# A change to a kernel

A Trainium2 kernel in Tile for eight cores. Each change is traced through the code before it is run; then its result is given, and at the end why.

## The inputs

From the reference program:

~~~python
D_MODEL = 2048
BATCH = 1
SEQ = 256
DEPTH = 1
GRID_W = 64
GM_GROUPS = 8
GM_HEAD = 128
GM_WIDTH = GM_GROUPS * GM_HEAD
CHUNK = 128
NA_HEADS = 16
NA_HEAD_DIM = 64
NA_WIDTH = NA_HEADS * NA_HEAD_DIM
NA_KR = 8
NA_KC = 16
N_BRANCH = 2
IN_COLS = 2 * GM_WIDTH + 3 * NA_WIDTH + N_BRANCH * D_MODEL
D_FF = 5504
CONV_W = 3
RMS_EPS = 1e-6
LN_EPS = 1e-5
NEG_INF = -1e30
kernel_name = "hybrid_gmlp_natten_convffn_encoder"
_drawn_inputs = setup_float32
def setup_float32(seed: int = 0) -> dict:
    key = jax.random.key(0)
    ks = jax.random.split(key, 17)
    f32 = jnp.float32
    n = lambda k, s: jax.random.normal(k, s, f32)
    return {
        "x": n(ks[0], (BATCH, SEQ, D_MODEL)),
        "norm_mix": 1.0 + 0.1 * n(ks[1], (DEPTH, D_MODEL)),
        "w_in": n(ks[2], (DEPTH, D_MODEL, IN_COLS)) * D_MODEL ** -0.5,
        "gm_ln_g": 1.0 + 0.1 * n(ks[3], (DEPTH, GM_WIDTH)),
        "gm_ln_b": 0.01 * n(ks[4], (DEPTH, GM_WIDTH)),
        "gm_w_s": n(ks[5], (DEPTH, GM_GROUPS, CHUNK, CHUNK)) * CHUNK ** -0.5,
        "gm_b_s": 1.0 + 0.1 * n(ks[6], (DEPTH, GM_GROUPS, CHUNK)),
        "na_rpb": 0.5 * n(ks[7], (DEPTH, NA_HEADS, 2 * NA_KR - 1, 2 * NA_KC - 1)),
        "w_branch": n(ks[8], (DEPTH, GM_WIDTH + NA_WIDTH, D_MODEL)) * GM_WIDTH ** -0.5,
        "w_out": n(ks[9], (DEPTH, D_MODEL, D_MODEL)) * D_MODEL ** -0.5,
        "norm_ffn": 1.0 + 0.1 * n(ks[10], (DEPTH, D_MODEL)),
        "w_up": n(ks[11], (DEPTH, D_MODEL, 2 * D_FF)) * D_MODEL ** -0.5,
        "conv_k": n(ks[12], (DEPTH, CONV_W, 2 * D_FF)) * CONV_W ** -0.5,
        "conv_b": 0.01 * n(ks[13], (DEPTH, 2 * D_FF)),
        "w_down": n(ks[14], (DEPTH, D_FF, D_MODEL)) * D_FF ** -0.5,
        "norm_final": 1.0 + 0.1 * n(ks[15], (D_MODEL,)),
    }
def setup_float32(seed=0):
    import zlib
    import numpy as np
    out = dict(_drawn_inputs(seed))
    spreads = {}
    factors = {'gm_ln_b': 8.0, 'conv_b': 8.0}
    for name, (base, spread) in spreads.items():
        noise = np.random.default_rng([zlib.crc32(name.encode()), seed]).standard_normal(out[name].shape)
        drawn = base * np.exp(spread * noise) if base else spread * noise
        out[name] = __import__('jax').numpy.asarray(drawn.astype(out[name].dtype))
    for name, factor in factors.items():
        out[name] = (out[name] * factor).astype(out[name].dtype)
    return out
def setup_inputs():
    return {k: jnp.asarray(v).astype(jnp.bfloat16) for k, v in setup_float32(0).items()}
~~~

## The kernel

This version passes the check below. Parts that the changes do not touch are left out, as marked.

~~~python
import numpy as np
from concourse import mybir, bass
BF = mybir.dt.bfloat16
F32 = mybir.dt.float32
ACT = mybir.ActivationFunctionType
ALU = mybir.AluOpType
AX = mybir.AxisListType
ALL = ("core_a", "core_b", "hbm")
GROUPS = [list(range(8))]
D = 2048
KT = 16
FF = 5504
FC = 688
NEG = -1e30
def input_shard_spec():
    return {
        "gm_ln_g": (None, ALL),
        "gm_ln_b": (None, ALL),
        "gm_w_s": (None, ALL, None, None),
        "gm_b_s": (None, ALL, None),
        "na_rpb": (None, ALL, None, None),
        "w_branch": (None, None, ALL),
        "w_out": (None, None, ALL),
        "norm_ffn": (None, ALL),
        "w_down": (None, None, ALL),
        "norm_final": (ALL,),
    }
def _constants():
    eye = np.eye(128, dtype=np.float32)
    rev = np.zeros((128, 128), dtype=np.float32)
    mask = np.zeros((128, 64), dtype=np.float32)
    for p in range(128):
        c = 63 - (p % 64)
        rev[p, (p // 64) * 64 + c] = 1.0
# ... lines 35 to 41 stand in the diff
    x = ins["x"][0]
    w_in = ins["w_in"][0]
    w_up = ins["w_up"][0]
    conv_k = ins["conv_k"][0]
    conv_b = ins["conv_b"]
    const_d = nc.inline_tensor(_constants().astype(mybir.dt.np(BF)))
    with tc.sbuf_pool(name="wts", bufs=1) as wts, \
            tc.sbuf_pool(name="per", bufs=1) as per, \
            tc.sbuf_pool(name="rot", bufs=2) as rot, \
            tc.psum_pool(name="ps", bufs=1) as ps, tc.manual_schedule():
        early_cm = tc.sbuf_pool(name="early", bufs=1)
        early = early_cm.__enter__()
        def big(shape, dt=F32, name="big"):
# ... lines 55 to 70 stand in the diff
        ident2 = per.tile([128, 128], BF, name="ident2")
        ones_f = per.tile([128, 128], F32, name="ones_f")
        ones_b = per.tile([128, 1], BF, name="ones_b")
        onesr = per.tile([1, 128], BF, name="onesr")
        neghalf = per.tile([128, 2], F32, name="neghalf")
        vecn = per.tile([19, 128], BF, name="vecn")
        vec = per.tile([128, 19], F32, name="vec")
        xn = early.tile([128, 2, D], BF, name="xn")
        xT = early.tile([128, KT, 256], BF, name="xT")
        xs = per.tile([128, 2, 256], BF, name="xs")
        bias = per.tile([128, 2, 6, 64], BF, name="bias")
        wsn = per.tile([128, 128], BF, name="wsn")
        wsT = per.tile([128, 128], BF, name="wsT")
        lnb = per.tile([128, 128], BF, name="lnb")
        bsr = per.tile([1, 128], BF, name="bsr")
        gfin = per.tile([128, 256], BF, name="gfin")
        ckn = per.tile([44, 128], BF, name="ckn")
        ck = per.tile([128, 44], F32, name="ck")
        st_all = per.tile([128, 8, 2, 6], F32, name="st_all")
        y_all = [per.tile([128, 8, 256], BF, name="y_all%d" % b) for b in range(2)]
        m_all = [per.tile([128, 8, 2, 128], BF, name="m_all%d" % a) for a in range(2)]
        h_all = [per.tile([128, 8, 2, 128], BF, name="h_all%d" % a) for a in range(2)]
        q_all = [per.tile([128, 8, 1], F32, name="q_all%d" % a) for a in range(2)]
        window = []
        stream = []
        small_loads = []
        held = []
        SYNC = mybir.DependencyInfo(mybir.DependencyClass.Sync, mybir.DependencyReason.DATA)
        def pump(n, depth=4):
            for _ in range(min(n, len(stream))):
                o_, i_ = stream.pop(0)
                ins_ = nc.sync.dma_start(out=o_, in_=i_).ins
                if len(window) >= depth:
                    tc.add_manual_dep(ins_, window[-depth].name, SYNC, reason="pace")
                while held:
                    tc.add_manual_dep(ins_, held.pop().name, SYNC, reason="behind the send")
                window.append(ins_)
                if small_loads:
                    o_, i_ = small_loads.pop(0)
                    nc.sync.dma_start(out=o_, in_=i_)
        nc.scalar.dma_start(out=vecn[0:16, :], in_=ins["norm_mix"][0].rearrange("(k p) -> k p", p=128))
        nc.scalar.dma_start(out=cst[:], in_=const_d[:])
        nc.scalar.dma_start(out=vecn[16:18, :], in_=ins["norm_ffn"][0].rearrange("(k p) -> k p", p=128))
        nc.scalar.dma_start(out=vecn[18:19, :], in_=ins["gm_ln_g"][:, :])
        for hf in range(2):
            for a in range(2):
                nc.sync.dma_start(out=xn[:, a, hf * 1024:(hf + 1) * 1024],
                                  in_=x[a * 128:(a + 1) * 128, hf * 1024:(hf + 1) * 1024])
        pid = nc.sync.partition_id()
        w_in_v = w_in.rearrange("(k p) f -> p k f", p=128)
        w_up_v = w_up.rearrange("(k p) f -> p k f", p=128)
        wbr_v = ins["w_branch"][0].rearrange("(b r p) f -> p b r f", p=128, r=8)
        wout_v = ins["w_out"][0].rearrange("(k p) f -> p k f", p=128)
        w_down = ins["w_down"][0]
        wd_r = w_down.rearrange("(r q) f -> r q f", r=8)
        def load_in(t, off, width):
            for i in range(0, KT, 4):
                stream.append((t[:, i:i + 4], w_in_v[:, i:i + 4, bass.ds(pid * width + off, width)]))
        def load_br(b):
# ... lines 130 to 140 stand in the diff
        stream.append((xs[:], x.rearrange("(a p) f -> p a f", p=128)[:, :, bass.ds(pid * 256, 256)]))
        for i in range(4):
            stream.append((wout[:, i * 4:(i + 1) * 4], wout_v[:, i * 4:(i + 1) * 4]))
        for w, off, n, nk in ((wu0, 0, 256, 4), (wu1, 256, 432, 2)):
# ... lines 145 to 154 stand in the diff
        pump(6)
        small_loads += [(wsn[:], ins["gm_w_s"][0, 0]),
                        (lnb[:], ins["gm_ln_b"][0:1, :].broadcast_to([128, 128])),
                        (bsr[:], ins["gm_b_s"][0])]
# ... lines 159 to 179 stand in the diff
            for j in range(2):
                for a in range(2):
                    nc.tensor.transpose(tp[:, j, a * 128:(a + 1) * 128],
                                        xn[:, a, (k + j) * 128:(k + j + 1) * 128], identb)
            return tp
        def xevac(k, tp):
            if k % 4 == 0:
                nc.vector.tensor_tensor(xT[:, k:k + 2, :], tp[:],
                                        vec[:, k:k + 2].unsqueeze(2).broadcast_to([128, 2, 256]), ALU.mult)
            else:
                for j in range(2):
                    nc.scalar.activation(xT[:, k + j, :], tp[:, j], ACT.Copy, scale=vec[:, k + j:k + j + 1])
        vps = small([128, 16], BF, name="vps")
        nc.tensor.transpose(vps[:], vecn[0:16, :], identb[0:16, 0:16])
        nc.vector.tensor_copy(vec[:, 0:16], vps[:])
        for k in range(0, KT, 2):
            xevac(k, xpose(k))
        square(0)
        square(1)
        nc.vector.tensor_tensor(rs[:], ss[:, :, 0], ss[:, :, 1], ALU.add)
        nc.vector.tensor_scalar(rs[:], rs[:], 1.0 / D, 1e-6, ALU.mult, ALU.add)
        nc.gpsimd.tensor_tensor(rs[:], rs[:], neghalf[:], ALU.pow)
        nc.vector.tensor_scalar(ident2[:], cst[:, 0:128], 2.0, None, ALU.mult)
        def bcast_rows(dst, cols):
            diag = rot.tile([128, 2, 128], F32, name="diag")
            for a in range(2):
                nc.vector.tensor_scalar(diag[:, a], cst[:, 0:128], cols[:, a:a + 1], None, ALU.mult)
            bp = small([128, 256], name="bp")
            nc.tensor.matmul(bp[:], lhsT=ones_f[:], rhs=diag[:].rearrange("p a t -> p (a t)"), start=True, stop=True)
            nc.vector.tensor_copy(dst, bp[:])
# ... lines 210 to 223 stand in the diff
                    pump(after)
            return send
        with cc_ctx as cc:
            send = sender(cc)
            def nat(w):
                p = big([128, 2, 128], name="nat")
                for a in range(2):
                    for k in range(KT):
                        nc.tensor.matmul(p[:, a], lhsT=xT[:, k, a * 128:(a + 1) * 128], rhs=w[:, k],
                                         start=k == 0, stop=k == KT - 1)
                return p
            def tr(w, lo, hi):
                p = big([128, 256], name="tr")
                for k in range(KT):
                    nc.tensor.matmul(p[:hi - lo], lhsT=w[:, k, lo:hi], rhs=xT[:, k, :], start=k == 0, stop=k == KT - 1)
                return p
            vgp = nat(wp["vg"])
            vg = per.tile([128, 2, 128], F32, name="vg")
            st = per.tile([128, 2, 6], F32, name="st")
            for a in range(2):
                nc.scalar.activation(vg[:, a], vgp[:, a], ACT.Gelu_apprx_tanh, scale=rs[:, a:a + 1])
            for a in range(2):
                nc.vector.bn_stats(st[:, a], vg[:, a])
            send(st_all[:], st[:])
            th = per.tile([128, 2, 2, 2, 128], BF, name="th")
            def gate_out(gp, dst, rb):
# ... lines 250 to 295 stand in the diff
            gadd = per.tile([128, 128], F32, name="gadd")
            nc.vector.tensor_copy(gadd[:], addp[:])
# ... lines 298 to 343 stand in the diff
                        nc.tensor.matmul(gbp[a][:, m], lhsT=wg["gb"][:, k, m * 128:(m + 1) * 128],
                                         rhs=xT[:, k, a * 128:(a + 1) * 128], start=k == 0, stop=k == KT - 1)
            def gate_b_out(a):
                gt = rot.tile([128, 2, 128], F32, name="gt")
                nc.vector.tensor_tensor(gt[:], gbp[a][:],
                                        rbc[:, a * 128:(a + 1) * 128].unsqueeze(1).broadcast_to([128, 2, 128]),
                                        ALU.mult)
                nc.scalar.activation(th[:, a, 1], gt[:], ACT.Tanh, scale=0.5)
            gbp = [big([128, 2, 128], name="gbp") for a in range(2)]
            for g in range(2):
                off = g * FF
                small_loads.extend([
                    (ckn[g * 15:g * 15 + 15, :],
                     conv_k[:, bass.ds(pid * FC + off, 640)].rearrange("t (m c) -> t m c", c=128)),
                    (ckn[30:33, g * 64:g * 64 + 48], conv_k[:, bass.ds(pid * FC + off + 640, 48)]),
                    (ckn[33 + g * 5:38 + g * 5, :],
                     conv_b[0, bass.ds(pid * FC + off, 640)].rearrange("(m c) -> m c", c=128)),
                    (ckn[43:44, g * 64:g * 64 + 48], conv_b[:, bass.ds(pid * FC + off + 640, 48)])])
            small_loads.append((gfin[:], ins["norm_final"][:].unsqueeze(0).broadcast_to([128, 256])))
            def branch(a, b):
                bp = big([128, 2, 128], name="brp")
                for m in range(2):
                    for r in range(8):
                        nc.tensor.matmul(bp[:, m], lhsT=wbr[:, b, r, m * 128:(m + 1) * 128],
                                         rhs=y_all[b][:, r, a * 128:(a + 1) * 128], start=r == 0, stop=r == 7)
                mg = rot.tile([128, 2, 128], F32, name="mg%d" % b)
                nc.vector.scalar_tensor_tensor(mg[:].rearrange("p m t -> p (m t)"),
# ... lines 371 to 376 stand in the diff
                for h in range(2):
                    for kt in range(2):
                        nc.tensor.transpose(pt[:, h, kt], pe_[:, 2 * t + h, kt * 128:(kt + 1) * 128], identb)
                pT = rot.tile([128, 2, 2, 128], BF, name="pT")
                nc.vector.tensor_copy(pT[:], pt[:])
                pTs.append(pT)
            mga = [branch(0, 0)]
            for t in range(2):
                op = small([128, 128], name="op")
                for h in range(2):
                    hs = slice(h * 64, (h + 1) * 64)
                    for kt in range(2):
# ... lines 389 to 398 stand in the diff
                    gate_b(1, [0, 1])
                    gate_b_out(1)
                mgb = branch(a, 1)
                nc.vector.tensor_tensor(msend[a][:], mga[a][:], mgb[:], ALU.add)
# ... lines 403 to 408 stand in the diff
            hg = per.tile([128, 2], F32, name="hg")
            nc.vector.tensor_scalar(hg[:], vec[:, 16:18], 0.5, None, ALU.mult)
            r2 = per.tile([128, 256], F32, name="r2")
            def qsum(a):
                qps = small([128, 1], name="qps")
                for m in range(2):
                    nc.tensor.matmul(qps[:], lhsT=sqx[a][:, m], rhs=ones_b[:], start=m == 0, stop=m == 1)
                qs = rot.tile([128, 1], F32, name="qs")
                nc.vector.tensor_copy(qs[:], qps[:])
                send(q_all[a][:], qs[:], "R p f -> S p R f", after=(None, 100)[a])
            for a in range(2):
                ts_ = slice(a * 128, (a + 1) * 128)
                xp = big([128, 2, 128], name="xp")
                for m in range(2):
                    ms = slice(m * 128, (m + 1) * 128)
                    nc.tensor.matmul(xp[:, m], lhsT=xs[:, a, ms], rhs=ident2[:], start=True, stop=False)
                    for k in range(KT):
                        nc.tensor.matmul(xp[:, m], lhsT=wout[:, k, ms], rhs=m_all[a][:, k // 2, k % 2],
                                         start=False, stop=k == KT - 1)
                nc.scalar.activation(hsend[a][:, 0], xp[:, 0], ACT.Copy, scale=hg[:, 0:1])
                nc.vector.tensor_scalar(hsend[a][:, 1], xp[:, 1], hg[:, 1:2], None, ALU.mult)
                if a == 1:
                    qsum(0)
                send(h_all[a][:], hsend[a][:], after=(3, None)[a])
                nc.scalar.activation(sqx[a][:], xp[:], ACT.Square, scale=0.5)
                nc.vector.tensor_scalar(x2[:, :, ts_], xp[:], 0.5, None, ALU.mult)
            def up_mm(dst, w, a, ks=range(KT)):
                for k in ks:
                    nc.tensor.matmul(dst, lhsT=w(k), rhs=h_all[a][:, k // 2, k % 2], start=k == 0, stop=k == KT - 1)
            def wslice(j, g):
                w = (wu0, wu0, wu1, wu1, wu1)[j]
                lo = (0, 128, 0, 128, 256)[j]
                return lambda k: w[:, k, g, lo:lo + 128]
            pair_ps = {j: big([128, 2, 256], name="upp") for j in range(2)}
            def up_half(j, g, a):
                up_mm(pair_ps[j][:, g, a * 128:(a + 1) * 128], wslice(j, g), a)
            up_mm(pair_ps[0][:, 0, 0:128], wslice(0, 0), 0, range(0, 8))
            qsum(1)
            up_mm(pair_ps[0][:, 0, 0:128], wslice(0, 0), 0, range(8, KT))
# ... lines 448 to 459 stand in the diff
                            shared_outs=[t[:] for t in [*a_all, a_tail, *f_all, *r_all]], sems=12)
        send = sender(cc2.__enter__())
        def row_rstd(dst, src_all):
            tmp = rot.tile([128, 8], F32, name="tmp")
            nc.vector.tensor_scalar(tmp[:], src_all[:].rearrange("p r f -> p (r f)"), 1.0 / D, 1e-6 / 8, ALU.mult,
                                    ALU.add)
            nc.vector.tensor_reduce(dst, tmp[:], AX.X, ALU.add)
            nc.gpsimd.tensor_tensor(dst, dst, neghalf[:, 0:1], ALU.pow)
        ckp = small([128, 44], BF, name="ckp")
        nc.tensor.transpose(ckp[:], ckn[:], identb[0:44, 0:44])
        nc.vector.tensor_copy(ck[:], ckp[:])
        sbuf = [late.tile([128, 2, 258], F32, name="s%d" % i) for i in range(3)]
        for s in sbuf:
            nc.vector.memset(s[:, :, 0:1], 0.0)
            nc.vector.memset(s[:, :, 257:258], 0.0)
        def conv_mid(c, s, g, cols):
            nc.scalar.activation(c, s[:, g, 1:257], ACT.Identity, bias=ck[:, cols[3]:cols[3] + 1],
                                 scale=ck[:, cols[1]:cols[1] + 1])
        def conv_sides(c, s, g, cols):
            for i, lo in ((0, 0), (2, 2)):
                nc.vector.scalar_tensor_tensor(c, s[:, g, lo:lo + 256], ck[:, cols[i]:cols[i] + 1], c,
                                               ALU.mult, ALU.add)
        up_half(0, 1, 0)
        up_half(0, 1, 1)
        rr_ = per.tile([128, 2], F32, name="rr_")
        for a in range(2):
            row_rstd(rr_[:, a:a + 1], q_all[a])
        bcast_rows(r2[:], rr_)
        up_half(1, 1, 0)
        up_half(1, 1, 1)
        def cols(j, g):
            return [g * 15 + j, g * 15 + 5 + j, g * 15 + 10 + j, 33 + g * 5 + j]
        def start_pair(j):
            s = sbuf[j % 3]
            nc.vector.tensor_tensor(s[:, :, 1:257], pair_ps[j][:], r2[:].unsqueeze(1).broadcast_to([128, 2, 256]),
                                    ALU.mult)
            c = lrot.tile([128, 2, 256], F32, name="c")
            for g in range(2):
                conv_mid(c[:, g], s, g, cols(j, g))
            return c
        def finish_pair(j, c):
            for g in range(2):
                conv_sides(c[:, g], sbuf[j % 3], g, cols(j, g))
            tt = lrot.tile([128, 256], F32, name="tt")
            nc.scalar.activation(tt[:], c[:, 0], ACT.Silu)
            asend = lrot.tile([128, 256], BF, name="asend")
            nc.gpsimd.tensor_tensor(asend[:], tt[:], c[:, 1], ALU.mult)
            send(a_all[j][:], asend[:], "R p f -> S p R f")
        c0 = start_pair(0)
        c1 = start_pair(1)
        finish_pair(0, c0)
        finish_pair(1, c1)
        for j in range(2, 5):
            pair_ps[j] = big([128, 2, 256], name="upp")
        for j in range(2, 5):
            up_half(j, 0, 0)
            up_half(j, 0, 1)
        for j in range(2, 5):
            up_half(j, 1, 0)
            up_half(j, 1, 1)
        for g in range(2):
            nc.vector.tensor_copy(wmx[:, :, g * 64:g * 64 + 48], wu1[:, :, g, 384:432])
        mp_ = big([128, 256], name="mixp")
        for a in range(2):
            up_mm(mp_[:, a * 128:(a + 1) * 128], lambda k: wmx[:, k], a)
        c2 = start_pair(2)
        c3 = start_pair(3)
        finish_pair(2, c2)
        c4 = start_pair(4)
        finish_pair(3, c3)
        s = sbuf[2]
        nc.vector.tensor_tensor(s[:, 0, 1:257], mp_[:], r2[:], ALU.mult)
        cm = lrot.tile([128, 2, 256], F32, name="c")
        mcols = [30, 31, 32, 43]
        conv_mid(cm[:, 0], s, 0, mcols)
        finish_pair(4, c4)
        conv_sides(cm[:, 0], s, 0, mcols)
        cv = lrot.tile([48, 256], F32, name="cv")
        nc.scalar.copy(cv[:], cm[64:112, 0])
        ttm = lrot.tile([128, 256], F32, name="tt")
        nc.scalar.activation(ttm[0:48], cm[0:48, 0], ACT.Silu)
        tsend = per.tile([48, 256], BF, name="tsend")
        nc.vector.tensor_tensor(tsend[:], ttm[0:48], cv[:], ALU.mult)
        for i in range(3):
            send(a_tail[:, i], tsend[i * 16:(i + 1) * 16, :], "R p f -> S (R p) f")
        dps = [big([128, 256], name="dp") for a in range(2)]
        def dn_mm(a, r, j):
            nc.tensor.matmul(dps[a][:], lhsT=a_all[j][:, r, a * 128:(a + 1) * 128], rhs=wdm[:, r, j], start=False,
                             stop=False, skip_group_check=True)
        def dn(a, js):
            ts_ = slice(a * 128, (a + 1) * 128)
            for j in js:
                if j == "res":
                    for m in range(2):
                        nc.tensor.matmul(dps[a][:, m * 128:(m + 1) * 128], lhsT=x2[:, m, ts_], rhs=identb,
                                         start=m == 0, stop=False, skip_group_check=True)
                elif j == "tail":
                    for i in range(3):
                        nc.tensor.matmul(dps[a][:], lhsT=a_tail[:, i, ts_], rhs=wdt[:, i], start=False,
                                         stop=i == 2, skip_group_check=True)
# ... lines 560 to 563 left out
        fss = [rot.tile([128, 1], F32, name="fss") for a in range(2)]
        def dn_out(a):
            fq = lrot.tile([128, 256], BF, name="fq")
            nc.scalar.activation(fq[:], dps[a][:], ACT.Square, accum_out=fss[a][:])
            nc.vector.tensor_tensor(fs[a][:], dps[a][:], gfin[:], ALU.mult)
            send(r_all[a][:], fss[a][:], "R p f -> S p R f")
            send(f_all[a][:], fs[a][:], "R p f -> S p R f", after=0)
        outs_ = [lrot.tile([128, 8, 256], BF, name="o") for a in range(2)]
        def dn_store_scale(a):
            rf = rot.tile([128, 1], F32, name="rf")
            row_rstd(rf[:], r_all[a])
            nc.vector.tensor_scalar(outs_[a][:, 0:5], f_all[a][:, 0:5], rf[:, 0:1], None, ALU.mult)
            nc.scalar.activation(outs_[a][:, 5:8], f_all[a][:, 5:8], ACT.Copy, scale=rf[:, 0:1])
        def dn_store(a):
            for lo, hi in ((0, 5), (5, 8)):
# ... lines 579 to 581 left out
                if a == 0:
                    tc.add_manual_dep(d.ins, held[-1].name, SYNC, reason="behind the last send")
# ... lines 584 to 599 left out
        late_cm.__exit__(None, None, None)
~~~

## The check

Each version is built for the chip and then run in the instruction-level simulator with its race detector on. The run must end, and the outputs must be finite and agree with the reference within bounds. A version can fail by a data race, a semaphore race, a deadlock, NaN or inf, wrong values, a read of memory that it has not written, or a refusal by the build. The simulator fills memory that was never written with NaN and refuses most reads of bytes that still belong to an earlier tile. Tile gives a tile its slot at its first write; tiles of one tag take their slots in the order in which the code first writes them, while other ready work may be reordered; a deadlock over slots is found when the kernel is built. The race detector takes semaphore waits and drains, with what follows from them, as order. Queue order serves between TensorE's matmuls and transposes, except in the row-tile case below; on another engine it does not order a compute instruction's write after an earlier compute instruction's read, whatever the distance. It also counts as data races, when nothing orders them, two engines on one PSUM bank and 32-partition quadrant, reads included; two matmuls from different row tiles of one tiling mode into one bank and quadrant; and two Pool instructions in which different Q7 cores both read or both write the same 16 partitions, the cores being counted from each operand's start partition. A wait on an engine's compute instruction covers its earlier compute instructions. Most reads of SBUF or PSUM bytes last written under another tensor's name are refused, padding included.

## Change 1, to the kernel above

~~~diff
--- before.py
+++ after.py
@@ -35,7 +35,9 @@
         lo = min(max(c - 8, 0), 48)
         mask[p, :] = NEG
         mask[p, lo:lo + 16] = 0.0
-    return np.concatenate([eye, rev, mask], axis=1)
+    scale = np.ones((128, 8), dtype=np.float32)
+    scale[:, 2:4] = 0.125
+    return np.concatenate([eye, rev, mask, scale], axis=1)
 def kernel(tc, ins, outs):
     nc = tc.nc
     out = outs[0][0]
@@ -55,16 +57,17 @@
             return ps.tile(shape, dt, name=name, tag="big", bufs=6)
         def small(shape, dt=F32, name="sm"):
             return ps.tile(shape, dt, name=name, tag="small", bufs=2)
-        wp = {n: early.tile([128, KT, 128], BF, name="w_" + n) for n in ("vg", "q", "k", "va", "u")}
+        wp = {n: early.tile([128, KT, 128], BF, name="w_" + n) for n in ("vg",)}
+        w4 = early.tile([128, KT, 512], BF, name="w_4")
+        asnd = early.tile([128, 8, 256], BF, name="asnd")
+        arcv = per.tile([128, 8, 256], BF, name="arcv")
         wg = {n: early.tile([128, KT, 256], BF, name="w_" + n) for n in ("ga", "gb")}
         wbr = wts.tile([128, 2, 8, 256], BF, name="wbr")
         wout = wts.tile([128, KT, 256], BF, name="wout")
         wu0 = wts.tile([128, KT, 2, 256], BF, name="wu0")
         wu1 = wts.tile([128, KT, 2, 432], BF, name="wu1")
         wmx = wts.tile([128, KT, 128], BF, name="wmx")
-        wdm = wts.tile([128, 8, 5, 256], BF, name="wdm")
-        wdt = wts.tile([128, 3, 256], BF, name="wdt")
-        cst = per.tile([128, 320], BF, name="cst")
+        cst = per.tile([128, 328], BF, name="cst")
         identb = cst[:, 0:128]
         revb = cst[:, 128:256]
         toep = per.tile([128, 2, 258], BF, name="toep")
@@ -130,11 +133,9 @@
             for i in range(2):
                 stream.append((wbr[:, b, i * 4:(i + 1) * 4], wbr_v[:, b, i * 4:(i + 1) * 4]))
         load_in(wp["vg"], 1024, 128)
+        for i in range(0, KT, 2):
+            stream.append((w4[:, i:i + 2], w_in_v[:, i:i + 2, bass.ds(pid * 512 + ((pid + 6) >> 3) * 1024, 512)]))
         load_in(wg["ga"], 5120, 256)
-        load_in(wp["u"], 0, 128)
-        load_in(wp["q"], 2048, 128)
-        load_in(wp["k"], 3072, 128)
-        load_in(wp["va"], 4096, 128)
         load_br(0)
         load_in(wg["gb"], 7168, 256)
         load_br(1)
@@ -145,10 +146,6 @@
             for g in range(2):
                 for i in range(0, KT, nk):
                     stream.append((w[:, i:i + nk, g], w_up_v[:, i:i + nk, bass.ds(pid * FC + g * FF + off, n)]))
-        for r in range(8):
-            stream.append((wdm[:, r], w_down[r * FC:r * FC + 640, :].rearrange("(j p) f -> p j f", p=128)))
-        for i in range(3):
-            stream.append((wdt[:, i], wd_r[:, 640 + i * 16:656 + i * 16, :]))
         tick = per.tile([1, 8], F32, name="tick")
         nc.gpsimd.memset(ckn[:], 0.0)
         nc.gpsimd.memset(wmx[:], 0.0)
@@ -159,21 +156,24 @@
         for rr in range(2):
             src = bass.AP(ins["na_rpb"], (5 - rr) * 31 - 48, [[1, 64], [465, 2], [1, 258]])
             small_loads.append((toep[rr * 64:rr * 64 + 64], src))
-        pump(24)
+        pump(13)
+        pv = nc.vector.partition_id()
+        pa = nc.scalar.partition_id()
+        pp = nc.tensor.partition_id()
         dummy = per.tile([128, 1], F32, name="dummy")
         nc.vector.memset(neghalf[:], -0.5)
         nc.scalar.activation(dummy[:], neghalf[:, 0:1], ACT.Gelu_apprx_tanh)
         nc.vector.memset(ones_f[:], 1.0)
         nc.vector.memset(ones_b[:], 1.0)
         nc.vector.memset(onesr[:], 1.0)
-        sq = early.tile([128, 2, 1024], BF, name="sq")
-        sq2 = early.tile([128, 2, 1024], BF, name="sq2")
+        sq = early.tile([128, 1024], BF, name="sq")
+        sq2 = early.tile([128, 1024], BF, name="sq2")
         ss = per.tile([128, 2, 2], F32, name="ss")
         rs = per.tile([128, 2], F32, name="rs")
         def square(hf):
             xh = slice(hf * 1024, (hf + 1) * 1024)
-            nc.scalar.activation(sq[:, hf], xn[:, 0, xh], ACT.Square, accum_out=ss[:, 0, hf:hf + 1])
-            nc.vector.scalar_tensor_tensor(sq2[:, hf], xn[:, 1, xh], 1.0, xn[:, 1, xh], ALU.mult, ALU.mult,
+            nc.scalar.activation(sq[:], xn[:, 0, xh], ACT.Square, accum_out=ss[:, 0, hf:hf + 1])
+            nc.vector.scalar_tensor_tensor(sq2[:], xn[:, 1, xh], 1.0, xn[:, 1, xh], ALU.mult, ALU.mult,
                                            accum_out=ss[:, 1, hf:hf + 1])
         def xpose(k):
             tp = big([128, 2, 256], BF, name="tp")
@@ -210,14 +210,14 @@
         rbc = per.tile([128, 256], F32, name="rbc")
         cc_ctx = tc.collective(
             replica_groups=GROUPS,
-            shared_outs=[t[:] for t in [st_all, *y_all, *m_all, *h_all, *q_all]],
-            sems=9)
+            shared_outs=[t[:] for t in [arcv, st_all, *y_all, *m_all, *h_all, *q_all]],
+            sems=10)
         def sender(cc):
             nsem = [0]
-            def send(dst, src, pattern="R p a f -> S p R a f", after=None):
+            def send(dst, src, pattern="R p a f -> S p R a f", after=None, form="repeat"):
                 s = cc.sems[nsem[0]]
                 nsem[0] += 1
-                n = cc.remote_dma_broadcast_einops(dst, src, remote_sem=s, repeat=pattern)
+                n = cc.remote_dma_broadcast_einops(dst, src, remote_sem=s, **{form: pattern})
                 cc.wait_inc(s, n, acquire=[dst])
                 if after is not None:
                     held.append(nc.gpsimd.memset(tick[:, len(window) % 8:len(window) % 8 + 1], 0.0).ins)
@@ -250,46 +250,50 @@
                 gt = rot.tile([128, 256], F32, name="gt")
                 nc.vector.tensor_tensor(gt[:], gp, rb, ALU.mult)
                 nc.scalar.activation(dst, gt[:].rearrange("p (a t) -> p a t", a=2), ACT.Tanh, scale=0.5)
-            gps = [tr(wg["ga"], m * 128, (m + 1) * 128) for m in range(2)]
-            bcast_rows(rbc[:], rs)
-            for m in range(2):
-                gate_out(gps[m][:], th[:, :, 0, m, :], rbc[:])
-            up_ = tr(wp["u"], 0, 128)
-            ut = per.tile([128, 256], F32, name="ut")
-            nc.vector.tensor_tensor(ut[:], up_[:], rbc[:], ALU.mult)
-            uT = per.tile([128, 256], F32, name="uT")
-            nc.scalar.activation(uT[:], ut[:], ACT.Gelu_apprx_tanh)
-            qT = per.tile([128, 256], BF, name="qT")
-            kT = per.tile([128, 256], BF, name="kT")
-            qp = tr(wp["q"], 0, 128)
-            vps2 = small([128, 19], BF, name="vps")
-            nc.tensor.transpose(vps2[:], vecn[:], identb[0:19, 0:19])
-            wsp = small([128, 128], BF, name="wsp")
-            nc.tensor.transpose(wsp[:], wsn[:], identb)
-            mv = per.tile([128, 2, 2], F32, name="mv")
-            lr = per.tile([128, 2], F32, name="lr")
-            sta = per.tile([128, 2, 8, 6], F32, name="sta")
-            nc.vector.tensor_copy(sta[:], st_all[:].rearrange("p r a s -> p a r s"))
-            for a in range(2):
-                nc.vector.bn_aggr(mv[:, a], sta[:, a].rearrange("p r s -> p (r s)"))
-            nc.vector.tensor_scalar(lr[:], mv[:, :, 1], 1e-5, None, ALU.add)
-            nc.gpsimd.tensor_tensor(lr[:], lr[:], neghalf[:], ALU.pow)
-            nc.vector.tensor_copy(vec[:, 16:19], vps2[:, 16:19])
-            nc.vector.tensor_copy(wsT[:], wsp[:])
-            nc.vector.scalar_tensor_tensor(qT[:], qp[:], 0.125, rbc[:], ALU.mult, ALU.mult)
-            kp = big([128, 256], name="tr")
-            def k_mm(ks):
-                for k in ks:
-                    nc.tensor.matmul(kp[:], lhsT=wp["k"][:, k], rhs=xT[:, k, :], start=k == 0, stop=k == KT - 1)
             def warm(n):
                 wp_ = small([128, 256], name="warm")
                 for _ in range(n):
                     nc.tensor.matmul(wp_[:], lhsT=identb, rhs=xT[:, 0, :], start=True, stop=True)
-            k_mm(range(0, 8))
+            rbs = early.tile([128, 256], F32, name="rbs")
+            fps = [big([128, 256], name="four") for t in range(4)]
+            def four(ts, ks):
+                for k in ks:
+                    for t in ts:
+                        nc.tensor.matmul(fps[t][:], lhsT=w4[:, k, t * 128:(t + 1) * 128], rhs=xT[:, k, :],
+                                         start=k == 0, stop=k == KT - 1)
+            four(range(4), range(0, 6))
+            bcast_rows(rbc[:], rs)
+            nc.vector.tensor_tensor(rbs[:], rbc[:], cst[:, bass.ds(pv + 320, 1)].broadcast_to([128, 256]), ALU.mult)
+            four(range(4), range(6, 12))
+            vps2 = small([128, 19], BF, name="vps")
+            nc.tensor.transpose(vps2[:], vecn[:], identb[0:19, 0:19])
+            nc.vector.tensor_copy(vec[:, 16:19], vps2[:, 16:19])
+            wsp = small([128, 128], BF, name="wsp")
+            nc.tensor.transpose(wsp[:], wsn[:], identb)
+            nc.vector.tensor_copy(wsT[:], wsp[:])
+            mv = per.tile([128, 2, 2], F32, name="mv")
+            lr = per.tile([128, 2], F32, name="lr")
+            sta = early.tile([128, 2, 8, 6], F32, name="sta")
+            nc.vector.tensor_copy(sta[:], st_all[:].rearrange("p r a s -> p a r s"))
+            for a in range(2):
+                nc.vector.bn_aggr(mv[:, a], sta[:, a].rearrange("p r s -> p (r s)"))
+            nc.vector.tensor_scalar(lr[:], mv[:, :, 1], 1e-5, None, ALU.add)
+            nc.gpsimd.tensor_tensor(lr[:], lr[:], neghalf[:], ALU.pow)
             vn = per.tile([128, 2, 128], BF, name="vn")
-            ysend = [per.tile([128, 256], BF, name="ysend%d" % b) for b in range(2)]
             for a in range(2):
                 nc.vector.tensor_scalar(vn[:, a], vg[:, a], mv[:, a, 0:1], lr[:, a:a + 1], ALU.subtract, ALU.mult)
+            for h in range(2):
+                win = toep[:, h]
+                win = bass.AP(win.tensor, win.offset, [win.ap[0], [31, 6], [1, 64]])
+                nc.gpsimd.tensor_tensor(bias[:, h], win, cst[:, 256:320].unsqueeze(1).broadcast_to([128, 6, 64]),
+                                        ALU.add)
+            for t in range(4):
+                four([t], range(12, KT))
+                nc.vector.tensor_tensor(asnd[:, bass.ds((pv & 1) * 4 + t, 1), :].squeeze(1), fps[t][:], rbs[:],
+                                        ALU.mult)
+            send(arcv[:], asnd[:], "R p S f -> S p R f", form="rearrange", after=7)
+            gps = [tr(wg["ga"], 0, 128)]
+            gate_out(gps[0][:], th[:, :, 0, 0, :], rbc[:])
             addp = small([128, 128], name="addp")
             nc.tensor.matmul(addp[:], lhsT=lnb[:], rhs=wsT[:], start=True, stop=False)
             nc.tensor.matmul(addp[:], lhsT=onesr[:], rhs=bsr[:], start=False, stop=True)
@@ -298,46 +302,54 @@
             mps = small([128, 2, 128], name="mp")
             for a in range(2):
                 nc.tensor.matmul(mps[:, a], lhsT=vn[:, a], rhs=wsT[:], start=True, stop=True)
+            mt = early.tile([128, 2, 128], F32, name="mt")
+            for a in range(2):
+                nc.vector.scalar_tensor_tensor(mt[:, a], mps[:, a], vec[:, 18:19], gadd[:], ALU.mult, ALU.add)
+            gps.append(tr(wg["ga"], 128, 256))
+            gate_out(gps[1][:], th[:, :, 0, 1, :], rbc[:])
+            sps = [big([128, 2, 256], name="sp") for h in range(2)]
             for h in range(2):
-                win = toep[:, h]
-                win = bass.AP(win.tensor, win.offset, [win.ap[0], [31, 6], [1, 64]])
-                nc.gpsimd.tensor_tensor(bias[:, h], win, cst[:, 256:320].unsqueeze(1).broadcast_to([128, 6, 64]),
-                                        ALU.add)
-            k_mm(range(8, 16))
-            nc.vector.tensor_tensor(kT[:], kp[:], rbc[:], ALU.mult)
-            warm(4)
-            nmx = per.tile([128, 4], F32, name="nmx")
+                for t in range(2):
+                    nc.tensor.matmul(sps[h][:, t], lhsT=revb,
+                                     rhs=bias[:, h, 2 - 2 * t:6 - 2 * t].rearrange("p j c -> p (j c)"),
+                                     start=t == 0, stop=False, skip_group_check=True)
+            def slot(p, n):
+                return bass.ds(((p >> 2) & 1) + 2 * n, 1)
+            nmx = per.tile([128, 2, 2], F32, name="nmx")
             den = per.tile([128, 4], F32, name="den")
             rden = per.tile([128, 4], F32, name="rden")
-            pe_ = per.tile([128, 4, 256], BF, name="pe_")
-            sps = []
-            for t in range(2):
-                for h in range(2):
-                    hs = slice(h * 64, (h + 1) * 64)
-                    sp = big([128, 256], name="sp")
-                    nc.tensor.matmul(sp[:], lhsT=revb,
-                                     rhs=bias[:, h, 2 - 2 * t:6 - 2 * t].rearrange("p j c -> p (j c)"),
-                                     start=True, stop=True)
-                    nc.tensor.matmul(sp[:], lhsT=qT[hs, t * 128:(t + 1) * 128], rhs=kT[hs, :],
-                                     start=False, stop=True, skip_group_check=True)
-                    sps.append(sp)
-            for i in range(4):
-                nc.vector.tensor_reduce(nmx[:, i:i + 1], sps[i][:], AX.X, ALU.max, negate=True)
-                nc.scalar.activation(pe_[:, i], sps[i][:], ACT.Exp, bias=nmx[:, i:i + 1],
-                                     accum_out=den[:, i:i + 1])
-            for a in range(2):
-                mt = rot.tile([128, 128], F32, name="mt")
-                nc.vector.scalar_tensor_tensor(mt[:], mps[:, a], vec[:, 18:19], gadd[:], ALU.mult, ALU.add)
-                nc.vector.tensor_tensor(ysend[0][:, a * 128:(a + 1) * 128], mt[:], uT[:, a * 128:(a + 1) * 128],
-                                        ALU.mult)
-            send(y_all[0][:], ysend[0][:], "R p f -> S p R f")
-            for i in range(4):
+            pe_ = early.tile([128, 4, 256], BF, name="pe_")
+            qkv = early.tile([128, 2, 256], BF, name="qkv")
+            for i, n in ((0, 1), (1, 2)):
+                nc.vector.tensor_copy(qkv[:, i], arcv[:, slot(pv, n), :].squeeze(1))
+            vaT = early.tile([128, 256], BF, name="vaT")
+            nc.scalar.copy(vaT[:], arcv[:, slot(pa, 3), :].squeeze(1))
+            for h in range(2):
+                hs = slice(h * 64, (h + 1) * 64)
+                for t in range(2):
+                    nc.tensor.matmul(sps[h][:, t], lhsT=qkv[hs, 0, t * 128:(t + 1) * 128], rhs=qkv[hs, 1],
+                                     start=False, stop=t == 1, skip_group_check=True)
+            vap = small([128, 2, 128], BF, name="vap")
+            for a in range(2):
+                nc.tensor.transpose(vap[:, a], vaT[:, a * 128:(a + 1) * 128], identb)
+            uT = early.tile([128, 2, 128], F32, name="uT")
+            nc.scalar.activation(uT[:].rearrange("p a t -> p (a t)"), arcv[:, slot(pa, 0), :].squeeze(1),
+                                 ACT.Gelu_apprx_tanh)
+            ysend = [per.tile([128, 256], BF, name="ysend%d" % b) for b in range(2)]
+            va = per.tile([128, 2, 128], BF, name="va")
+            for h in range(2):
+                nc.vector.tensor_reduce(nmx[:, h], sps[h][:], AX.X, ALU.max, negate=True)
+                for t in range(2):
+                    i = 2 * t + h
+                    nc.scalar.activation(pe_[:, i], sps[h][:, t], ACT.Exp, bias=nmx[:, h, t:t + 1],
+                                         accum_out=den[:, i:i + 1])
+            nc.vector.tensor_tensor(ysend[0][:], mt[:].rearrange("p a t -> p (a t)"),
+                                    uT[:].rearrange("p a t -> p (a t)"), ALU.mult)
+            send(y_all[0][:], ysend[0][:], "R p f -> S p R f", after=2)
+            nc.vector.tensor_copy(va[:], vap[:])
+            for i in (0, 2, 1, 3):
                 nc.vector.reciprocal(rden[:, i:i + 1], den[:, i:i + 1])
                 nc.vector.tensor_scalar(pe_[:, i], pe_[:, i], rden[:, i:i + 1], None, ALU.mult)
-            vap = nat(wp["va"])
-            va = per.tile([128, 2, 128], BF, name="va")
-            for a in range(2):
-                nc.vector.tensor_scalar(va[:, a], vap[:, a], rs[:, a:a + 1], None, ALU.mult)
             def gate_b(a, ms):
                 for m in ms:
                     for k in range(KT):
@@ -371,6 +383,8 @@
                                                th[:, a, b].rearrange("p m t -> p (m t)"), 1.0,
                                                bp[:].rearrange("p m t -> p (m t)"), ALU.add, ALU.mult)
                 return mg
+            gate_b(0, [0, 1])
+            gate_b_out(0)
             pTs = []
             for t in range(2):
                 pt = small([128, 2, 2, 128], BF, name="pt")
@@ -389,10 +403,8 @@
                         nc.tensor.matmul(op[hs, :], lhsT=va[:, kt, hs], rhs=pTs[t][:, h, kt],
                                          start=kt == 0, stop=kt == 1)
                 nc.scalar.copy(ysend[1][:, t * 128:(t + 1) * 128], op[:])
-            send(y_all[1][:], ysend[1][:], "R p f -> S p R f", after=6)
+            send(y_all[1][:], ysend[1][:], "R p f -> S p R f", after=3)
             mga.append(branch(1, 0))
-            gate_b(0, [0, 1])
-            gate_b_out(0)
             msend = [per.tile([128, 2, 128], BF, name="msend%d" % a) for a in range(2)]
             for a in range(2):
                 if a == 1:
@@ -403,6 +415,18 @@
                 send(m_all[a][:], msend[a][:], after=(2, 1)[a])
             nc.scalar.activation(dummy[:], neghalf[:, 0:1], ACT.Silu)
             early_cm.__exit__(None, None, None)
+            late_cm = tc.sbuf_pool(name="late", bufs=1, reuse_waits="tile")
+            late = late_cm.__enter__()
+            a_all = [late.tile([128, 8, 256], BF, name="a_all%d" % j) for j in range(5)]
+            a_tail = late.tile([128, 3, 256], BF, name="a_tail")
+            f_all = [late.tile([128, 8, 256], BF, name="f_all%d" % a) for a in range(2)]
+            r_all = [late.tile([128, 8, 1], F32, name="r_all%d" % a) for a in range(2)]
+            wdm = late.tile([128, 8, 5, 256], BF, name="wdm")
+            wdt = late.tile([128, 3, 256], BF, name="wdt")
+            for r in range(8):
+                stream.append((wdm[:, r], w_down[r * FC:r * FC + 640, :].rearrange("(j p) f -> p j f", p=128)))
+            for i in range(3):
+                stream.append((wdt[:, i], wd_r[:, 640 + i * 16:656 + i * 16, :]))
             hsend = [per.tile([128, 2, 128], BF, name="hsend%d" % a) for a in range(2)]
             sqx = [per.tile([128, 2, 128], BF, name="sqx%d" % a) for a in range(2)]
             x2 = per.tile([128, 2, 256], BF, name="x2")
@@ -448,12 +472,6 @@
             up_half(1, 0, 0)
             up_half(0, 0, 1)
             up_half(1, 0, 1)
-        late_cm = tc.sbuf_pool(name="late", bufs=1, reuse_waits="tile")
-        late = late_cm.__enter__()
-        a_all = [late.tile([128, 8, 256], BF, name="a_all%d" % j) for j in range(5)]
-        a_tail = late.tile([128, 3, 256], BF, name="a_tail")
-        f_all = [late.tile([128, 8, 256], BF, name="f_all%d" % a) for a in range(2)]
-        r_all = [late.tile([128, 8, 1], F32, name="r_all%d" % a) for a in range(2)]
         lrot_cm = tc.sbuf_pool(name="lrot", bufs=2, reuse_waits="tile")
         lrot = lrot_cm.__enter__()
         cc2 = tc.collective(replica_groups=GROUPS,
~~~

### Trace

1. Hunks in order.
 - `_constants`, `cst`: eight columns added; 320 becomes 328 wide.
 - `wp` keeps only vg; new `w4`, `asnd` (early) and `arcv` (per); `wdm` and `wdt` leave `wts`.
 - Stream: eight `w4` loads replace u, q, k, va; the `wdm`/`wdt` loads move.
 - `pump(24)` becomes `pump(13)`; partition ids are taken on three engines; `sq`/`sq2` are halved.
 - Collective: `arcv` joins, sems 9 to 10, `send` gains `form`.
 - The projection, attention and gating code is rewritten: four `four` banks, `sps` as two full banks, dynamic slots.
 - `gate_b(0)` moves ahead of the transposes; `late` opens inside the first collective.

2. Which columns does each core load? The offset is `pid * 512 + ((pid + 6) >> 3) * 1024`. Core 0 gives 0 and core 1 gives 512 (u). Core 2 gives 1024+1024=2048 (q), core 4 gives 3072 (k), core 7 gives 3584+1024=4608, ending at 5120 (va). The vg block is skipped. Core c therefore holds tensor c>>1, and groups (c&1)*4 to (c&1)*4+3. The indices are right.

3. Scale: `cst[:, bass.ds(pv + 320, 1)]` selects column 322 or 323, value 0.125, on cores 2 and 3 only, which hold q. The others get 1. `rbs` is complete before the four `asnd` multiplies. The scale is exact in bf16.

4. Stream supply. The order is vg 4, w4 8, ga 4, br0 2, gb 4, br1 2, xs 1, wout 4, wu0 8, wu1 16. `pump(6)` and `pump(13)` issue 19, so `four` and `ga` are covered. `after=7` reaches 26, covering gb and br1. `after=2` gives 28, `after=3` gives 31 (wout ends at 29), (2,1) gives 34 and `after=3` gives 37, which ends wu0. The last 100 issues wu1, wdm and wdt, already appended. The five small loads go out during `pump(13)`. No reader precedes its load.

5. Semaphores. Sends are st, arcv, two y, two m, two h and two q: ten, equal to `sems=10`. Each takes a separate `cc.sems` entry, so no wait is met by another transfer's increment.

6. PSUM. A `four` tile is 1 KiB in a bank; four of them plus two `tr` fill the six big slots. The two `sp` tiles then take slots whose readers, the `asnd` multiplies, come earlier. `gbp[0]`, `brp` and later tiles follow in first-write order. Small slots alternate; `mps` is read by `mt` before `pt` needs its slot. No cycle appears.

7. Does the packed `sps[h]` bank accumulate correctly? At t=0 `start=True` clears the bank's bits, and at t=1 `start=False` overwrites where bits are clear, as the Trainium skill's PSUM page states. The q-k matmuls then add onto both halves. Head 0 uses rows 0-63 into bank `sps[0]`, head 1 rows 64-127 into `sps[1]`: different row tiles, different banks. This closes.

8. Softmax indices: `nmx[:, h]` is [128,2] from a [128,2,256] reduce; `i = 2*t+h` matches `pe_[:, 2 * t + h]` in the later transposes. Vector may reduce `sps[1]` while Scalar reads `sps[0]`; the banks differ.

9. Space. `late` now holds a_all 20480, a_tail 1536, f_all 8192, wdm 20480, wdt 1536, r_all 64 and s 6192 bytes, plus lrot 19456, about 78 KB against early's roughly 68 KB. `wts` fell by 22016 while `arcv` adds 4096 to `per`, which loses ut, uT, qT, kT, pe_ and sta. Before, early was about 61 KB above the larger `wts`. The peak falls. `reuse_waits="tile"` ties late writes to early releases, `asnd`'s send included.

10. Who writes `asnd` before the send? The only writer is `asnd[:, bass.ds((pv & 1) * 4 + t, 1), :]` for t in 0..3. Core 0 writes slots 0, 1, 2, 3; core 7 writes slots 4, 5, 6, 7. On every core four of eight slots, 4 × 512 = 2048 bytes per partition, have no writer. `asnd` occurs nowhere else in the diff, and it is a new name, so no left-out unchanged line can fill it; the diff adds no memset.

11. Does the send read those slots? `send(arcv[:], asnd[:], "R p S f -> S p R f", form="rearrange", after=7)` passes all of `asnd[:]`; S runs over eight destinations, and destination S receives slot S of each source R. Core 0 thus sends slots 4 to 7 to cores 4 to 7, all never written. Nothing limits the source to the written half.

12. Are the stray bytes used afterwards? Readers take `slot(p, n)` = ((p>>2)&1) + 2n. Core 5 reads slots 1, 3, 5, 7, from odd sources, which wrote slots 4 to 7; its slot 5 is valid. Core 0 reads 0, 2, 4, 6, from even sources that wrote slots 0 to 3. So no arithmetic takes a stray slot, and the outputs would not show NaN. The fault, if enforced, lies at the send's own read of unwritten SBUF, which the check names as a failure, not in a value downstream.

13. Remaining places: `ysend[0]` multiplies `mt` and `uT`, both channel by token; `va` comes from transposes of `vaT`, already scaled by `rbc`. `sq` is rewritten by its own engine as a tracked tile. GpSimd's `bias` add touches SBUF only. All close.

14. Weighing: the one fault found is the send of four unwritten `asnd` slots per core, met on every schedule, early in the run. If only consumption by compute were checked, the version would pass, since step 12 closes the readers. The forecast is a refused read of memory never written.

Verdict before the run: it reads memory that it has not written, or goes out of bounds (chance of passing: 35 in 100).

### Result

The version read memory that it had not written, or went out of bounds.

~~~text
concourse.bass_interp.WorkerFailure: Worker process crashed during simulation: 1 (exit code 1), 2 (exit code 1), 3 (exit code 1), 4 (exit code 1), 5 (exit code 1), 6 (exit code 1), 7 (exit code 1), 8 (exit code 1)
Worker 1 raised RuntimeError: Attempt to read data for sbuf tensor asnd_114 (id: 8) accessed memory that's uninitialized
(The other workers' errors are in this exception's `raised`, and on stderr.)
~~~

## Trying a fix

Steps 10 and 11 found this fault. The message's `asnd` (printed as `asnd_114`) is the send's source; only slots `(pv & 1) * 4 + t` are written, yet `send` reads all eight. A repair that keeps this send must define the other four before the send; one whole-tile memset does so for both parities.

~~~diff
--- before.py
+++ after.py
@@ -150,4 +150,5 @@
         nc.gpsimd.memset(ckn[:], 0.0)
         nc.gpsimd.memset(wmx[:], 0.0)
+        nc.gpsimd.memset(asnd[:], 0.0)
         pump(6)
         small_loads += [(wsn[:], ins["gm_w_s"][0, 0]),
~~~

The memset writes all eight slots, and Tile orders the four Vector writes after it and the send after both. Receivers select only slots carrying projections, so the zeros reach no arithmetic. No tile, semaphore or byte is added. The new cross-engine write pair involves a runtime offset, which Tile has to track. The larger risk is a fault behind the first one: the reads of `arcv`, the packed score banks or the earlier opening of `late`. Chance of passing: 80 in 100.

The patched version passed the check.

The run confirms that defining the four slots per core suffices for the check; the patched version was not run on a chip. It only quiets the check: the zeros travel to `arcv` slots that no core selects, as the stray bytes would have. The price is a Pool memset for which the Vector multiplies wait, half of it rewritten by them. The run also clears the later hunks that the forecast doubted, though none was tested alone.

## Why change 1 failed

The deciding rule is the check's: no read of memory that the version has not written. A `rearrange=` transfer is a push, so the sender's own read of its source is enough to break it. Before the change no such source existed: u, q, k and va were computed and used on their own core, and the printed sends took buffers whose every byte had been written. By the code a chip would carry stale bytes into slots nobody reads, with the outputs unharmed.

The trace in hindsight. The forecast was right. Step 10 decided it and step 12 rightly kept the fault at the send's own read. The result settles the doubt left in step 14, "if only consumption by compute were checked, the version would pass": the read by the send is enough. The patched version's pass bears out step 12, since zeros in the unwritten slots leave the outputs in agreement.

To carry over. When a change sends a whole buffer, or reads it in any other way, count what each core has written of it against all that is read, even where nobody uses the rest. A core-dependent index on the writes, as here, makes a gap easy to miss.
